# A change to a kernel

A Trainium2 kernel in raw Bass. Each change is traced through the code before it is run; then its result is given, and at the end why.

## The inputs

From the reference program:

~~~python
D_MODEL = 1024
BATCH = 1
SEQ = 256
DEPTH = 2
CHUNK = 64
WINDOW = 128
WINDOW_CHUNKS = WINDOW // CHUNK
EPS = 1e-6
NEG_INF = -1e30
N_Q_HEADS = 8
N_KV_HEADS = 2
HEAD_DIM = 64
ATTN_WIDTH = N_Q_HEADS * HEAD_DIM
KV_WIDTH = N_KV_HEADS * HEAD_DIM
GLA_HEADS = 4
GLA_WIDTH = D_MODEL - ATTN_WIDTH
GLA_HEAD_V = GLA_WIDTH // GLA_HEADS
GLA_KEY_WIDTH = GLA_WIDTH // 2
GLA_HEAD_K = GLA_KEY_WIDTH // GLA_HEADS
GATE_RANK = 16
GATE_TAU = 16.0
D_FF = 2816
IN_COLS = ATTN_WIDTH + 2 * KV_WIDTH + 2 * GLA_KEY_WIDTH + GLA_WIDTH + GATE_RANK + GLA_WIDTH
kernel_name = "hymba_swa_sink_gla_macaron"
_drawn_inputs = setup_inputs
def setup_inputs(seed: int = 0) -> dict:
    key = jax.random.key(seed)
    ks = jax.random.split(key, 24)
    nrm = lambda k, shape, scale: jax.random.normal(k, shape, jnp.float32) * scale
    gain = lambda k, shape: 1.0 + 0.02 * jax.random.normal(k, shape, jnp.float32)
    L, D, F = DEPTH, D_MODEL, D_FF
    return {
        "x": jax.random.normal(ks[0], (BATCH, SEQ, D), jnp.float32),
        "ffn1_norm": gain(ks[1], (L, D)),
        "ffn1_w_gate": nrm(ks[2], (L, D, F), D ** -0.5),
        "ffn1_w_up": nrm(ks[3], (L, D, F), D ** -0.5),
        "ffn1_w_down": nrm(ks[4], (L, F, D), F ** -0.5),
        "mix_norm": gain(ks[5], (L, D)),
        "w_in": nrm(ks[6], (L, D, IN_COLS), D ** -0.5),
        "attn_sinks": nrm(ks[7], (L, N_Q_HEADS), 0.5),
        "attn_out_norm": gain(ks[8], (L, ATTN_WIDTH)),
        "gla_gate_up": nrm(ks[9], (L, GATE_RANK, GLA_KEY_WIDTH), GATE_RANK ** -0.5),
        "gla_gate_bias": nrm(ks[10], (L, GLA_KEY_WIDTH), 0.1),
        "gla_out_norm": gain(ks[11], (L, GLA_HEAD_V)),
        "w_out": nrm(ks[12], (L, D, D), D ** -0.5),
        "ffn2_norm": gain(ks[13], (L, D)),
        "ffn2_w_gate": nrm(ks[14], (L, D, F), D ** -0.5),
        "ffn2_w_up": nrm(ks[15], (L, D, F), D ** -0.5),
        "ffn2_w_down": nrm(ks[16], (L, F, D), F ** -0.5),
        "final_norm": gain(ks[17], (D,)),
    }
def setup_inputs(seed=0):
    import zlib
    import numpy as np
    out = dict(_drawn_inputs(seed))
    spreads = {}
    factors = {'ffn1_norm': 3.634,
     'attn_out_norm': 13.384,
     'gla_gate_bias': 2.728,
     'gla_out_norm': 20.429,
     'ffn2_norm': 6.114,
     'final_norm': 8.248,
     'attn_sinks': 4.845}
    for name, (base, spread) in spreads.items():
        noise = np.random.default_rng([zlib.crc32(name.encode()), seed]).standard_normal(out[name].shape)
        drawn = base * np.exp(spread * noise) if base else spread * noise
        out[name] = __import__('jax').numpy.asarray(drawn.astype(out[name].dtype))
    for name, factor in factors.items():
        out[name] = (out[name] * factor).astype(out[name].dtype)
    return out
~~~

## The kernel

This version passes the check below. Parts that the changes do not touch are left out, as marked.

~~~python
from contextlib import ExitStack
import concourse.bass as bass
from concourse import mybir
F32 = mybir.dt.float32
F32R = mybir.dt.float32r
I32 = mybir.dt.int32
ALU = mybir.AluOpType
ACT = mybir.ActivationFunctionType
AX = mybir.AxisListType
P = 128
SEQ = 256
D = 1024
DEPTH = 2
KT = D // P
TT = SEQ // P
FF = 2816
UC = 256
GROUPS = FF // UC
FT = UC // P
CHUNK = 64
NCH = SEQ // CHUNK
HEADS = 8
HD = 64
GH = 4
DK = 64
RANK = 16
TAU = 16.0
EPS = 1e-6
SLOT = KT * UC
WIDE = UC + RANK
C_Q, C_K = 0, 512
C_QG, C_KG, C_VG, C_RG = 768, 1024, 1280, 1808
G_MIX, G_FFN2, G_NEXT = 0, KT, 2 * KT
G_ATT = 3 * KT
G_BIAS = G_ATT + 4
G_GLA = G_BIAS + 2
G_SINK = G_GLA + 1
G_UP = G_SINK + HEADS
NPAR = G_UP + 256
SEEN = 320
K_DIST, K_MASK, K_ID = 0, SEEN, SEEN + P
NCST = K_ID + P
FU = 3 * GROUPS
MU = 15
LU = 2 * FU + MU
FFN_TURN = (0, (FU + MU) // 3)
MIX_TURN = FU // 3
TURNS = LU // 3
FIRST = [(0,), (1,), (2, 3), (4, 5), (6, 7)]
LAST = len(FIRST) - 1
QUEUED = 2
WO_K = [(0,), (1,), (2, 3), (4,), (5,), (6, 7)]
WIDTH = [SLOT, KT * WIDE] + [SLOT] * 7 + [D * len(ks) for ks in WO_K]
(M_KV, M_V1, M_Q0, M_Q1, M_QG, M_KG, M_V0, M_R0, M_R1, M_WO) = range(10)
PAIRED = [M_Q0, M_Q1, M_WO, M_WO + 1, M_WO + 2]
STEP = 32
STACK = 3 * STEP
BLOCKS = ((1, 64, 192), (0, 256, 128))
ST = 1
WARM = 11
SETS = 6
KEEP = 10
ENDS = [(0, 2), (2, 4), (4, 5), (5, 6), (6, 8)]
RS = 8
MAGIC = float(0x5F3759DF)
def head(s):
    return s // 2 + 4 * (s % 2)
def trunk(nc, xt, par_d, gain0_d, cst_d, fg, fu, fd, w_in, w_out, out):
    ctx = ExitStack()
    with ctx:
        def sb(name, shape, dt=F32):
            return ctx.enter_context(nc.sbuf_tensor(name, shape, dt))
        def sem(name):
            return ctx.enter_context(nc.semaphore(name))
# ... lines 75 to 88 left out
        cst = sb("cst", [P, NCST])
# ... lines 90 to 123 left out
        S = sb("S", [P, HEADS, 3 * P])
        PT = sb("PT", [P, HEADS, 3 * P])
# ... lines 126 to 128 left out
        L = sb("L", [P, HEADS, 2])
# ... lines 130 to 132 left out
        AT = sb("AT", [P, 8, P])
        Sta = sb("Sta", [P, 3, 2, P])
        sg = sb("sg", [P, 4, SEQ])
        at32 = work[:, 0:4, :]
        o_tok = work[:, 4:8, :].rearrange("p (t a) c -> p t (a c)", t=TT)
        o_sq = sq[:, 4:8, :].rearrange("p (t a) c -> p t (a c)", t=TT)
        sg_tok = sg[:, :, :].rearrange("p (t a) c -> p t (a c)", t=TT)
        def o_tile(tt, h):
            return ps[1 + h % 2][:, tt * UC + h // 2 * P:tt * UC + (h // 2 + 1) * P]
        at_parts = h_parts[:, :, :, :].rearrange("p (a b) f t -> p a (b f) t", a=2)
        mixhi = [at_parts[:, 0, k, :] for k in range(4)] + [xhi[:, k, :] for k in range(4, KT)]
        mixlo = [at_parts[:, 1, k, :] for k in range(4)] + [xlo[:, k, :] for k in range(4, KT)]
        ps = [ctx.enter_context(nc.psum_tensor(f"ps{i}", [P, 512], F32)) for i in range(8)]
        acc = [ps[4 + i][:, :].rearrange("p (m t) -> p m t", m=2) for i in range(4)]
        def tiles(bank):
            return ps[bank][:, :].rearrange("p (m t) -> p m t", m=2)
        def split_views(slot, width, halves):
            r, h, lo = raw[:, slot, 0:width], whi[:, slot, 0:width], wlo[:, slot, 0:width]
            if halves:
                r = r.rearrange("p (h n c) -> p h n c", h=2, c=HD)
                h, lo = (w.rearrange("p (n h c) -> p h n c", h=2, c=HD) for w in (h, lo))
            return r, h, lo
        ident = cst[:, K_ID:K_ID + P]
        dist = cst[:, K_DIST:K_DIST + SEEN]
        mask = cst[:, K_MASK:K_MASK + P].bitcast(I32)
# ... lines 158 to 170 left out
        s_cst = sem("cst_loaded")
# ... lines 172 to 218 left out
        def first_piece(q, u, ks, signal):
            w, c = ((fg[0], 0), (fu[0], 0), (fg[0], UC), (fu[0], UC))[u]
            q.dma_start(raw[:, u % 3, ks[0] * UC:(ks[-1] + 1) * UC].rearrange("p (k c) -> p k c", k=len(ks)),
                        w[0, ks[0] * P:(ks[-1] + 1) * P, c:c + UC].rearrange("(k p) c -> p k c", p=P)
                        ).then_inc(signal, 16)
        @block.sync
        def _(sp):
            def load(slot, turn, src, width, shape):
                sp.wait_ge(lo_done, 3 * turn + slot - 2)
                sp.sem_inc(waits_met, 1)
                dst = raw[:, slot, 0:width]
                if shape:
                    dst = dst.rearrange(*shape[0], **shape[1])
                sp.dma_start(dst, src).then_inc(loaded[slot], 16)
            by_k = (("p (k c) -> p k c",), dict(k=KT))
            by_f = (("p (k c) -> p k c",), dict(k=FT))
            def up_unit(w, l, g):
                return w[bass.ds(l, 1), :, bass.ds(g * UC, UC)].rearrange("a (k p) c -> p (a k) c", p=P)
            def down_unit(w, l, g):
                return w[bass.ds(l, 1), bass.ds(g * UC, UC), :].rearrange("a (k p) c -> p (a k) c", p=P)
            def group0(f, l, turn):
                load(0, turn, up_unit(fg[f], l, 0), SLOT, by_k)
                load(1, turn, up_unit(fu[f], l, 0), SLOT, by_k)
            def group(f, l, g, turn):
                load(2, turn + g - 1, up_unit(fg[f], l, g), SLOT, by_k)
                load(0, turn + g, up_unit(fu[f], l, g), SLOT, by_k)
                load(1, turn + g, down_unit(fd[f], l, g - 1), SLOT, by_f)
# ... lines 246 to 252 left out
            for p in range(KT // 2):
                if p + 1 < LAST:
                    sp.wait_ge(lo_piece, 3 * (p + 1) + 1)
                else:
                    sp.wait_ge(lo_done, 1)
                sp.sem_inc(waits_met, 1)
                first_piece(sp, 3, (2 * p, 2 * p + 1), s_fourth[p])
            for l in range(DEPTH):
# ... lines 261 to 267 left out
                if l:
                    sp.wait_ge(up_step, 2 * l)
                else:
                    sp.wait_ge(s_set, SETS)
                sp.sem_inc(waits_met, 1)
# ... lines 273 to 282 left out
                for i in range(MU):
# ... lines 284 to 286 left out
                    elif i in PAIRED:
                        if i in (M_Q0, M_Q1):
                            c = C_Q + (i - M_Q0) * P
                            dst = raw[:, i % 3, 0:SLOT].rearrange("p (h k c) -> p h k c", h=2, k=KT)
                            halves = [(dst[:, h], wi[:, :, c + h * 4 * HD:c + h * 4 * HD + P]) for h in range(2)]
                        else:
                            ks = WO_K[i - M_WO]
                            wo = w_out[bass.ds(l, 1), 0:512, :].rearrange("a (h j p) c -> h p (a j) c", h=2, p=HD)
                            halves = [(raw[HD * h:HD * h + HD, i % 3, 0:WIDTH[i]].rearrange(
                                "p (k c) -> p k c", k=len(ks)), wo[h, :, ks[0]:ks[-1] + 1, :]) for h in range(2)]
                        sp.wait_ge(lo_done, 3 * (tm + i // 3) + i % 3 - 2)
# ... lines 298 to 300 left out
                        continue
                    else:
                        ks = WO_K[i - M_WO]
                        shape = (("p (k c) -> p k c",), dict(k=len(ks)))
# ... lines 305 to 321 left out
        def _(pe):
            def three(o, w_hi, w_lo, x_hi, x_lo, start, stop):
                pe.matmul(o, w_hi, x_hi, start=start, stop=False, skip_group_check=True)
                pe.matmul(o, w_hi, x_lo, start=False, stop=False, skip_group_check=True)
                return pe.matmul(o, w_lo, x_hi, start=False, stop=stop, skip_group_check=True)
            def split_ready(slot, turn):
                pe.wait_ge(lo_done, 3 * turn + slot + 1)
            def weights(slot, k, per, a, n):
                return (whi[:, slot, k * per + a:k * per + a + n], wlo[:, slot, k * per + a:k * per + a + n])
            def sum_of(m, alone):
                return tiles(2)[:, 0, :] if alone and m == KT - 1 else acc[m // 2][:, m % 2, :]
            def up_tile(o, slot, ft):
                for k in range(KT):
                    w_hi, w_lo = weights(slot, k, UC, ft * P, P)
                    last = three(o, w_hi, w_lo, xhi[:, k, :], xlo[:, k, :], k == 0, k == KT - 1)
                return last
            def up(slot, turn, bank):
                split_ready(slot, turn)
                for ft in range(FT):
                    last = up_tile(tiles(bank)[:, ft, :], slot, ft)
                last.then_inc(unit_done, 1)
            def down(slot, turn, hb, first, alone=False, halves=False):
                if halves:
                    pe.wait_ge(half_split, 1)
                else:
                    split_ready(slot, turn)
                for ft in range(FT):
                    if halves and ft:
                        split_ready(slot, turn)
                    for m in range(KT):
                        w_hi, w_lo = weights(slot, ft, D, m * P, P)
                        last = three(sum_of(m, alone), w_hi, w_lo, hhi[hb][:, ft, :], hlo[hb][:, ft, :],
                                     first and ft == 0 and (m % 2 == 0 or (alone and m == KT - 1)), False)
                last.then_inc(unit_done, 1)
            def finish(slot, turn, per_k, x_hi, x_lo):
                split_ready(slot, turn)
                for m in range(KT):
                    for n, (h, lo) in enumerate(zip(x_hi, x_lo)):
                        w_hi, w_lo = weights(slot, n, per_k, m * P, P)
                        last = three(sum_of(m, False), w_hi, w_lo, h, lo, False, n == len(x_hi) - 1)
                    if m == KT - 1:
                        last.then_inc(unit_done, 1)
                    elif m % 2:
                        last.then_inc(acc_pair, 1)
            def finish_two(turn, grp):
                def add(m, slot, ft, stop=False):
                    w_hi, w_lo = weights(slot, ft, D, m * P, P)
                    return three(sum_of(m, True), w_hi, w_lo, hhi[slot - 1][:, ft, :], hlo[slot - 1][:, ft, :], False, stop)
                split_ready(1, turn)
                for m in range(KT):
                    add(m, 1, 0)
                for ms in ((0, 1), (2, 3), (4, 5), (6,), (7,)):
                    for m in ms:
                        last = add(m, 1, 1)
                    if ms[0] == 0:
                        pe.wait_ge(hlo_done, grp + GROUPS)
                        split_ready(2, turn)
                    elif ms[0] == KT - 1:
                        last.then_inc(unit_done, 1)
                    for m in ms:
                        add(m, 2, 0)
                        last = add(m, 2, 1, stop=True)
                    last.then_inc(unit_done if ms[0] == KT - 1 else acc_pair, 1)
            def square_sums(v):
                pe.wait_ge(sqsum_done, v + 1)
                for t in range(TT):
                    last = pe.matmul(ps[3][:, t:t + 1], sqsum[:, t * P:(t + 1) * P], ones[:, 0:1],
                                     start=True, stop=True, skip_group_check=True)
                last.then_inc(ss_done, 1)
            def spread(o, call, y, n):
                pe.wait_ge(rs_step, RS * (call + 1))
                for i in range(n):
                    last = pe.transpose(o[i // 4][:, i % 4 * P:(i % 4 + 1) * P], y[:, i:i + 1].to_broadcast([P, P]), ident)
                return last
            def half_rows(bank):
                for _ in range(2):
                    pe.matmul(ps[bank][:, 0:P], ident[0:HD, :], ident[0:HD, :],
                              start=True, stop=True, skip_group_check=True)
            def spread_r(call, y):
                spread([ps[3][:, 256:512]], call, y, TT).then_inc(rb_ps, 1)
            def up_pairs(bank, slot, v):
                for p in range(KT // 2):
                    for ft in range(FT):
                        for k in (2 * p, 2 * p + 1):
                            if ft == 0:
                                pe.wait_ge(xlo_done, KT * v + k + 1)
                            w_hi, w_lo = weights(slot, k, UC, ft * P, P)
                            last = three(tiles(bank)[:, ft, :], w_hi, w_lo, xhi[:, k, :], xlo[:, k, :],
                                         k == 0 and ft == 0, k == KT - 1)
                last.then_inc(unit_done, 1)
            def piece_hi(u, p, bank):
                if p < LAST:
                    pe.wait_ge(hi_piece, 3 * p + u + 1)
                else:
                    pe.wait_ge(hi_done, u + 1)
                for k in FIRST[p]:
                    for ft in range(FT):
                        pe.matmul(tiles(bank)[:, ft, :], weights(u, k, UC, ft * P, P)[0], xhi[:, k, :],
                                  start=k == 0 and ft == 0, stop=False, skip_group_check=True)
            def piece_lo(u, p, bank):
                for k in FIRST[p]:
                    pe.wait_ge(xlo_done, k + 1)
                    for ft in range(FT):
                        pe.matmul(tiles(bank)[:, ft, :], weights(u, k, UC, ft * P, P)[0], xlo[:, k, :],
                                  start=False, stop=False, skip_group_check=True)
                if p < LAST:
                    pe.wait_ge(lo_piece, 3 * p + u + 1)
                else:
                    split_ready(u, 0)
                for k in FIRST[p]:
                    for ft in range(FT):
                        last = pe.matmul(tiles(bank)[:, ft, :], weights(u, k, UC, ft * P, P)[1], xhi[:, k, :],
                                         start=False, stop=k == KT - 1, skip_group_check=True)
                if p == LAST:
                    last.then_inc(unit_done, 1)
                elif u == 0:
                    last.then_inc(first_free, 1)
            def first_units():
                for p in range(len(FIRST)):
                    piece_hi(0, p, 2)
                    if p < 2:
                        piece_hi(1, p, 7)
                    piece_lo(0, p, 2)
                    if p == LAST:
                        square_sums(0)
                    if p >= 2:
                        piece_hi(1, p, 7)
                    piece_hi(2, p, 0)
                    piece_lo(1, p, 7)
                    if p == LAST:
                        pe.wait_ge(s_cst, 16)
                        spread_r(0, rs_y)
                        half_rows(5)
                    piece_lo(2, p, 0)
                for p in range(KT // 2):
                    if p < KT // 2 - 1:
                        pe.wait_ge(lo_piece, 3 * LAST + p + 1)
                    else:
                        split_ready(0, 1)
                    for ft in range(FT):
                        for k in (2 * p, 2 * p + 1):
                            w_hi, w_lo = weights(0, k, UC, ft * P, P)
                            last = three(tiles(1)[:, ft, :], w_hi, w_lo, xhi[:, k, :], xlo[:, k, :],
                                         k == 0 and ft == 0, k == KT - 1)
                last.then_inc(unit_done, 1)
            def begin_ffn(v, t):
                split_ready(0, t)
                up_pairs(2, 0, v)
                split_ready(1, t)
                pe.wait_ge(resid_up, 4 * (v + 1))
                up_tile(tiles(7)[:, 0, :], 1, 0)
                square_sums(v)
                up_tile(tiles(7)[:, 1, :], 1, 1).then_inc(unit_done, 1)
            def ffn(f, l):
                t = l * TURNS + FFN_TURN[f]
                v = 3 * l + 2 * f
                grp = (2 * l + f) * GROUPS
                if l == 0 and f == 0:
                    first_units()
                else:
                    split_ready(2, t)
                    up_tile(tiles(0)[:, 0, :], 2, 0)
                    spread_r(5 * l + 4 * f, rs_y)
                    up_tile(tiles(0)[:, 1, :], 2, 1).then_inc(unit_done, 1)
                    up(0, t + 1, 1)
                pe.wait_ge(hlo_done, grp + 1)
                if f:
                    pe.wait_ge(resid_up, 4 * (3 * l + 3))
                else:
                    pe.wait_ge(resid_up, 4 * (3 * l + 1))
                alone = f == 1 and l == DEPTH - 1
                down(1, t + 1, 0, True, alone, l == 0 and f == 0)
                if l == 0 and f == 0:
                    half_rows(3)
                with pe.Fori(2, GROUPS - alone) as g:
                    pe.wait_ge(a_done, grp + g)
                    up(2, t + g - 1, 0)
                    pe.wait_ge(u_done, grp + g)
                    up(0, t + g, 1)
                    pe.wait_ge(hlo_done, grp + g)
                    down(1, t + g, 0, False, alone)
                if alone:
                    g = GROUPS - 1
                    pe.wait_ge(a_done, grp + g)
                    up(2, t + g - 1, 0)
                    pe.wait_ge(u_done, grp + g)
                    up(0, t + g, 1)
                    pe.wait_ge(hlo_done, grp + g)
                    finish_two(t + g, grp)
                    return
                pe.wait_ge(hlo_done, grp + GROUPS)
                finish(2, t + GROUPS - 1, D, [hhi[1][:, i, :] for i in range(FT)],
                       [hlo[1][:, i, :] for i in range(FT)])
            def project(i, t, o, between=None):
                slot, turn = i % 3, t + i // 3
                split_ready(slot, turn)
                for ft in range(FT):
                    last = up_tile(o[:, ft, :], slot, ft)
                    if ft == 0 and between:
                        between()
                last.then_inc(unit_done, 1)
            def project_tokens(i, t, outs, between=None):
                slot, turn = i % 3, t + i // 3
                split_ready(slot, turn)
                per = WIDTH[i] // KT
                for tt in range(TT):
                    for k in range(KT):
                        w_hi, w_lo = weights(slot, k, per, 0, per)
                        x = slice(tt * P, (tt + 1) * P)
                        last = three(outs[tt], xhi[:, k, x], xlo[:, k, x], w_hi, w_lo, k == 0, k == KT - 1)
                    if tt == 0 and between:
                        between()
                last.then_inc(unit_done, 1)
            def scores(s, l):
                j, b, bank = s // 2, HD * (s % 2), 4 + s % 4
                if s >= 4:
                    pe.wait_ge(S_ev, HEADS * l + s - 3)
                for t, a, n in BLOCKS:
                    last_key = (t + 1) * P
                    last = pe.matmul(ps[bank][:, a:a + n], qT[b:b + HD, j, t * P:(t + 1) * P],
                                     kv[b:b + HD, 0, last_key - n:last_key],
                                     start=True, stop=True, skip_group_check=True)
                last.then_inc(sc_ps, 1)
            def turn_probs(s, l):
                bank = 5 + s % 3
                pe.wait_ge(pn_done, HEADS * l + s + 1)
                if s < 3:
                    pe.wait_ge(S_ev, HEADS * (l + 1))
                else:
                    pe.wait_ge(pt_ev, HEADS * l + s - 2)
                for b in range(3):
                    last = pe.transpose(ps[bank][:, b * P:(b + 1) * P], S[:, s, b * P:(b + 1) * P], ident)
                last.then_inc(pt_ps, 1)
            def mix(l):
                t = l * TURNS + MIX_TURN
                v = 3 * l + 1
                ev = l + 1
                split_ready(0, t)
                up_pairs(0, 0, v)
# ... lines 561 to 563 left out
                def rank_tokens():
                    pe.wait_ge(rb_done, v + 1)
                    pe.wait_ge(lr_hi, 2 * ev)
                    pe.wait_ge(lr_lo, ev)
                    for tt in range(TT):
                        last = pe.transpose(ps[3][0:STACK, tt * P:(tt + 1) * P], lr_tok[:, tt, :], ident)
                    last.then_inc(lr_ps, 1)
                project(M_Q0, t, tiles(7), rank_tokens)
                pe.wait_ge(kv_ev, ev)
                pe.wait_ge(lr_ev, ev)
                for tt in range(TT):
                    last = pe.transpose(ps[3][:, tt * P:(tt + 1) * P], kv[:, 1, tt * P:(tt + 1) * P], ident)
                last.then_inc(vt_ps, 1)
                pe.wait_ge(up_step, 2 * ev)
                for j in range(2):
                    last = pe.matmul(tiles(4)[:, j, :], up_w[:, j * P:(j + 1) * P], glr[:, :],
                                     start=True, stop=True, skip_group_check=True)
                last.then_inc(logit_ps, 1)
                project(M_Q1, t, tiles(0))
# ... lines 583 to 597 left out
                for j in range(2):
                    for tt in range(TT):
                        for h in (2 * j, 2 * j + 1):
                            b, c = DK * (h % 2), (2 * j + tt) * P
                            last = pe.matmul(ps[3 + h % 2][:, c:c + P], ke[b:b + DK, j, tt * P:(tt + 1) * P],
                                             qe[b:b + DK, j, tt * P:(tt + 1) * P],
                                             start=True, stop=True, skip_group_check=True)
                            if j == 1 and tt == TT - 1:
                                last.then_inc(A_ps, 1)
                pe.wait_ge(qg_ev, ev)
                pe.wait_ge(kend_done, ev)
                for j in range(2):
                    for tt in range(TT):
                        last = pe.transpose(ps[1][:, (2 * j + tt) * P:(2 * j + tt + 1) * P],
                                            kend[:, j, tt * P:(tt + 1) * P], ident)
                last.then_inc(ket_ps, 1)
                for s in range(HEADS):
                    turn_probs(s, l)
                for j in range(4):
                    bank = (7, 5)[j // 2]
                    pe.wait_ge(pt_ev, HEADS * l + max(2 * j + 2, (6, 7)[j // 2]))
                    for s in (2 * j, 2 * j + 1):
                        b = HD * (s % 2)
                        o = tiles(bank)[b:b + HD, j % 2, :]
                        pe.matmul(o[:, 0:P], va[:, 0, b:b + HD], PT[:, s, 2 * P:3 * P],
                                  start=True, stop=True, skip_group_check=True)
                        pe.matmul(o[:, P:2 * P], va[:, 0, b:b + HD], PT[:, s, 0:P],
                                  start=True, stop=False, skip_group_check=True)
                        last = pe.matmul(o[:, P:2 * P], va[:, 1, b:b + HD], PT[:, s, P:2 * P],
                                         start=False, stop=True, skip_group_check=True)
                    if j % 2:
                        last.then_inc(pv_ps, 1)
                pe.wait_ge(ket_ev, ev)
                pe.wait_ge(v_ev, 4 * ev)
                pe.wait_ge(pt_ev, HEADS * ev)
                pe.sem_inc(waits_met, 1)
                for c in range(3):
                    if c == 1:
                        pe.wait_ge(A_ev, 2 * ev)
                        pe.sem_inc(waits_met, 1)
                    for h in range(GH):
                        j, b, r = h // 2, DK * (h % 2), CHUNK * (c % 2)
                        o = ps[(6, 4, 6)[c]][b:b + DK, (c // 2 * 2 + j) * P:(c // 2 * 2 + j + 1) * P]
                        last = pe.matmul(o, ket[r:r + CHUNK, 2 * j + c // 2, b:b + DK],
                                         vg[r:r + CHUNK, c // 2, h * P:(h + 1) * P],
                                         start=True, stop=True, skip_group_check=True)
                last.then_inc(upd_ps, 1)
                def attention_sums():
                    pe.wait_ge(asum_done, ev)
                    for tt in range(TT):
                        last = pe.matmul(ps[3][:, tt:tt + 1], sqsum_a[:, tt * P:(tt + 1) * P], ones[:, 0:1],
                                         start=True, stop=True, skip_group_check=True)
                    last.then_inc(ass_done, 1)
                project_tokens(M_R0, t, [ps[0][:, 0:UC], ps[0][:, UC:2 * UC]], attention_sums)
                pe.wait_ge(kg_ev, ev)
                for tt in range(TT):
                    for h in range(GH):
                        pe.matmul(o_tile(tt, h), AT[:, 4 * (h % 2) + 2 * (h // 2) + tt, :], vg[:, tt, h * P:(h + 1) * P],
                                  start=tt == 0 and h < 2, stop=False, skip_group_check=True)
                spread([ps[3][:, 256:512]], 5 * l + 2, rs_y, TT).then_inc(rA_ps, 1)
                pe.wait_ge(st_done, 5 * ev)
                for c in range(1, NCH):
                    for h in range(GH):
                        j, b, r = h // 2, DK * (h % 2), CHUNK * (c % 2)
                        last = pe.matmul(o_tile(c // 2, h)[r:r + CHUNK, :], qe[b:b + DK, j, c * CHUNK:(c + 1) * CHUNK],
                                         Sta[b:b + DK, c - 1, j, :], start=False, stop=True, skip_group_check=True)
                        if c == NCH - 1 and h >= 2:
                            last.then_inc(o_ps, 1)
                pe.wait_ge(sg_done, 4 * l + 2)
                project_tokens(M_R1, t, [ps[0][:, 0:UC], ps[0][:, UC:2 * UC]])
                pe.wait_ge(at_ev, 2 * ev)
                for i in range(M_WO, MU - 1):
                    slot, turn = i % 3, t + i // 3
                    split_ready(slot, turn)
                    ks = WO_K[i - M_WO]
                    if ks[0] < 4:
                        pe.wait_ge(mlo_done, 4 * l + 1 + ks[0] // 2)
                    else:
                        pe.wait_ge(mlo_done, 4 * l + 3)
                    for n, k in enumerate(ks):
                        for m in range(KT):
                            w_hi, w_lo = weights(slot, n, D, m * P, P)
                            last = three(acc[m // 2][:, m % 2, :], w_hi, w_lo, mixhi[k], mixlo[k],
                                         k == 0 and m % 2 == 0, False)
                    last.then_inc(unit_done, 1)
                    if i == M_WO + 1:
                        pe.wait_ge(og_done, 2 * ev)
                        for h in range(GH):
                            for tt in range(TT):
                                last = pe.transpose(ps[3 * (h // 2)][:, (h % 2 * TT + tt) * P:(h % 2 * TT + tt + 1) * P],
                                                    o_tok[:, tt, h * P:(h + 1) * P], ident)
                            if h % 2:
                                last.then_inc(og_ps, 1)
                        half_rows(1)
                pe.wait_ge(mlo_done, 4 * ev)
                i, ks = MU - 1, WO_K[-1]
                finish(i % 3, t + i // 3, D, [mixhi[k] for k in ks], [mixlo[k] for k in ks])
            pe.sem_inc(unit_done, ST)
            pe.wait_ge(s_set, 1)
            for _ in range(WARM):
                pe.matmul(ps[3][:, 0:P], ones[:, :], ones[:, :], start=True, stop=True, skip_group_check=True)
            pe.wait_ge(s_set, SETS)
            for l in range(DEPTH):
                ffn(0, l)
                mix(l)
                begin_ffn(3 * l + 2, l * TURNS + FFN_TURN[1])
                ffn(1, l)
                if l < DEPTH - 1:
                    begin_ffn(3 * (l + 1), (l + 1) * TURNS)
            def column_sums(squares, first=False, last=False):
                for t in range(TT):
                    done = pe.matmul(ps[3][:, t:t + 1], squares[:, t * P:(t + 1) * P], ones[:, 0:1],
                                     start=first and t == 0, stop=last, skip_group_check=True)
                return done
            def tile_sums(m, **flags):
                pe.wait_ge(sq_done, 2 * (3 * DEPTH - 1) + m - 2)
                return column_sums(sq[:, m, :], **flags)
            tile_sums(6, first=True)
            pe.wait_ge(sqsum_done, 3 * DEPTH + 1)
            column_sums(sqsum[:, :])
            tile_sums(7, last=True).then_inc(ss_done, 1)
            for _ in range(KEEP):
                pe.transpose(ps[1][:, 0:P], ident, ident)
            spread_r(5 * DEPTH, rs_y)
            spread([ps[0]], 5 * DEPTH, rs_y, TT).then_inc(rb_ps, 1)
        @block.scalar
        def _(act):
            def split_hi(slot, turn, width=SLOT, halves=False):
                act.wait_ge(loaded[slot], 16 * (turn if slot else turn - 1))
                act.wait_ge(unit_done, ST + 3 * turn + slot - 2)
                r, h, _ = split_views(slot, width, halves)
                nc.scalar.activation(h, r, ACT.Copy).then_inc(hi_done, 1)
            def first_hi(u, p):
                act.wait_ge(s_piece[u][p], 16)
                c = slice(FIRST[p][0] * UC, (FIRST[p][-1] + 1) * UC)
                nc.scalar.activation(whi[:, u, c], raw[:, u, c], ACT.Copy
                                     ).then_inc(hi_piece if p < LAST else hi_done, 1)
            def fourth_hi(p):
                act.wait_ge(s_fourth[p], 16)
                if p + 1 < LAST:
                    act.wait_ge(first_free, p + 2)
                else:
                    act.wait_ge(unit_done, ST + 1)
                c = slice(2 * p * UC, (2 * p + 2) * UC)
                nc.scalar.activation(whi[:, 0, c], raw[:, 0, c], ACT.Copy
                                     ).then_inc(hi_piece if p < KT // 2 - 1 else hi_done, 1)
            def half_hi(ft):
                act.wait_ge(loaded[1], 16)
                act.wait_ge(unit_done, ST + 2)
                c = slice(ft * D, (ft + 1) * D)
                nc.scalar.activation(whi[:, 1, c], raw[:, 1, c], ACT.Copy).then_inc(hi_done if ft else half_up, 1)
            def gains(v, gain):
                for p in range(KT // 2):
                    act.wait_ge(resid_up, 4 * v + p + 1)
                    for m in (2 * p, 2 * p + 1):
                        nc.scalar.activation(xhi[:, m, :], resid[:, m, :], ACT.Copy,
                                             scale=gain[:, m:m + 1]).then_inc(xhi_done, 1)
            def squares():
                for half in range(2):
                    four = slice(4 * half, 4 * half + 4)
                    nc.scalar.activation(sq[:, four, :], resid[:, four, :], ACT.Square).then_inc(sq_done, 1)
            def silu(n):
                act.wait_ge(a_done, n + 1)
                nc.scalar.activation(s32[:, :, :], a32[:, :, :], ACT.Silu).then_inc(silu_done, 1)
            def h_hi(hb, n, turn=None):
                act.wait_ge(h_done, n + 1)
                if turn is not None:
                    act.wait_ge(unit_done, ST + 3 * turn + 2)
                nc.scalar.activation(hhi[hb][:, :, :], h32[:, :, :], ACT.Copy).then_inc(hhi_done, 1)
            def ffn(f, l, after):
                t = l * TURNS + FFN_TURN[f]
                grp = (2 * l + f) * GROUPS
                if l or f:
                    split_hi(0, t + 1)
                    split_hi(1, t + 1)
                    silu(grp)
                    h_hi(0, grp)
                else:
                    silu(0)
                    half_hi(0)
                    h_hi(0, 0)
                    half_hi(1)
                with act.Fori(1, GROUPS - 1) as g:
                    split_hi(2, t + g)
                    silu(grp + g)
                    split_hi(0, t + g + 1)
                    h_hi(0, grp + g, t + g)
                    split_hi(1, t + g + 1)
                g = GROUPS - 1
                split_hi(2, t + g)
                silu(grp + g)
                h_hi(1, grp + g)
                after()
            def mix(l):
                t = l * TURNS + MIX_TURN
                ev = l + 1
                def split_mix(i):
                    if i in PAIRED:
                        in_slot = [u for u in PAIRED if u % 3 == i % 3]
                        act.wait_ge(half_loaded[i % 3], 16 * (len(in_slot) * l + in_slot.index(i) + 1))
                    split_hi(i % 3, t + i // 3, WIDTH[i], halves=i in (M_Q0, M_Q1))
                def v_out(i, outs):
                    act.wait_ge(unit_done, ST + 3 * t + i + 1)
                    h = UC * (i == M_V1)
                    for tt in range(TT):
                        nc.scalar.activation(vg[:, tt, h:h + UC], outs[tt], ACT.Copy, scale=rcol[:, tt:tt + 1]
                                             ).then_inc(v_ev, 1)
# ... lines 805 to 834 left out
                def exps(half):
                    act.wait_ge(nm_done, 2 * l + half + 1)
                    for s in range(4 * half, 4 * half + 4):
                        for tt, a, n in BLOCKS:
                            e = nc.scalar.activation(S[:, s, a:a + n], S[:, s, a:a + n], ACT.Exp,
                                                     bias=nm[:, s, tt:tt + 1], accum_out=L[:, s, tt:tt + 1])
                        e.then_inc(exp_done, 1)
                    act.wait_ge(ds_done, 2 * l + half + 1)
                    nc.scalar.activation(es[:, 4 * half:4 * half + 4, :], ds[:, 4 * half:4 * half + 4, :],
                                         ACT.Exp).then_inc(es_done, 1)
                def probs_out(s):
                    act.wait_ge(pt_ps, HEADS * l + s + 1)
                    nc.scalar.copy(PT[:, s, :], ps[5 + s % 3][:, 0:3 * P]).then_inc(pt_ev, 1)
# ... lines 848 to 864 left out
                def gate_out(i):
                    act.wait_ge(unit_done, ST + 3 * t + i + 1)
                    c = UC * (i == M_R1)
                    for tt in range(TT):
                        nc.scalar.activation(sg_tok[:, tt, c:c + UC], ps[0][:, tt * UC:(tt + 1) * UC], ACT.Silu,
                                             scale=rcol[:, tt:tt + 1]).then_inc(sg_done, 1)
# ... lines 871 to 876 left out
                for p in range(2):
                    act.wait_ge(o_ps, 2 * l + p + 1)
                    for h in (p, p + 2):
                        for tt in range(TT):
                            e = nc.scalar.activation(o_sq[:, tt, h * P:(h + 1) * P], o_tile(tt, h), ACT.Square,
                                                     accum_out=osum[:, GH * tt + h:GH * tt + h + 1])
                    e.then_inc(osq_done, 1)
                gate_out(M_R1)
# ... lines 885 to 910 left out
                def to_mixer():
                    split_hi(0, t0 + MIX_TURN, WIDTH[0])
                    split_hi(1, t0 + MIX_TURN, WIDTH[1])
                    act.wait_ge(s_par, 16 * (l + 1))
                    gains(3 * l + 1, par[:, G_MIX:G_MIX + KT])
# ... lines 916 to 923 left out
                def to_next():
                    if l < DEPTH - 1:
                        split_hi(0, t0 + TURNS)
                        split_hi(1, t0 + TURNS)
                        gains(3 * l + 3, par[:, G_NEXT:G_NEXT + KT])
                        split_hi(2, t0 + TURNS)
                        squares()
                ffn(1, l, to_next)
            v = 3 * DEPTH
            def scaled(m):
                nc.scalar.activation(work[:, m, :], resid[:, m, :], ACT.Copy,
                                     scale=par[:, G_NEXT + m:G_NEXT + m + 1]).then_inc(scaled_done, 1)
# ... lines 936 to 948 left out
        def _(dve):
            def split_lo(slot, turn, width=SLOT, halves=False):
                dve.wait_ge(hi_done, 3 * turn + slot + 1)
                r, h, lo = split_views(slot, width, halves)
                nc.vector.tensor_tensor(lo, r, h.bitcast(F32), ALU.subtract).then_inc(lo_done, 1)
            def gain_lo(v, m, gain):
                dve.wait_ge(xhi_done, KT * v + m + 1)
                nc.vector.scalar_tensor_tensor(out=xlo[:, m, :], in0=resid[:, m, :], scalar=gain[:, m:m + 1],
                                               in1=xhi[:, m, :].bitcast(F32), op0=ALU.mult, op1=ALU.subtract
                                               ).then_inc(xlo_done, 1)
            def first_lo(u, p):
                if p < LAST:
                    dve.wait_ge(hi_piece, 3 * p + u + 1)
                else:
                    dve.wait_ge(hi_done, u + 1)
                c = slice(FIRST[p][0] * UC, (FIRST[p][-1] + 1) * UC)
                nc.vector.tensor_tensor(wlo[:, u, c], raw[:, u, c], whi[:, u, c].bitcast(F32), ALU.subtract
                                        ).then_inc(lo_piece if p < LAST else lo_done, 1)
            def fourth_lo(p):
                if p < KT // 2 - 1:
                    dve.wait_ge(hi_piece, 3 * LAST + p + 1)
                else:
                    dve.wait_ge(hi_done, 4)
                c = slice(2 * p * UC, (2 * p + 2) * UC)
                nc.vector.tensor_tensor(wlo[:, 0, c], raw[:, 0, c], whi[:, 0, c].bitcast(F32), ALU.subtract
                                        ).then_inc(lo_piece if p < KT // 2 - 1 else lo_done, 1)
            def half_lo(ft):
                if ft:
                    dve.wait_ge(hi_done, 5)
                else:
                    dve.wait_ge(half_up, 1)
                c = slice(ft * D, (ft + 1) * D)
                nc.vector.tensor_tensor(wlo[:, 1, c], raw[:, 1, c], whi[:, 1, c].bitcast(F32), ALU.subtract
                                        ).then_inc(lo_done if ft else half_split, 1)
            def residual(v, last_unit, scale, gain):
                for p in range(KT // 2):
                    if p < 3:
                        dve.wait_ge(acc_pair, 3 * (v - 1) + p + 1)
                    else:
                        dve.wait_ge(unit_done, ST + last_unit + 1)
                    x = resid[:, 2 * p:2 * p + 2, :]
# ... lines 990 to 999 left out
                def then(k, ins):
                    ins.then_inc(rs_step, 1)
                    if k < RS:
                        dve.wait_ge(rs_step, base + k)
# ... lines 1004 to 1016 left out
            def add_eps(o, x, y, count):
                return nc.vector.scalar_tensor_tensor(out=o, in0=x, scalar=EPS * count / P, in1=y,
                                                      op0=ALU.add, op1=ALU.add)
            def norm_r(v, call, y):
                dve.wait_ge(ss_done, v + 1)
                rsqrt(call, ps[3][:, 0:TT], TT, D, y[:, 0:TT])
            def flat(a, b):
                return sq[:, a:b, :].rearrange("p m t -> p (m t)")
            def sum_squares(v, steps):
                dve.wait_ge(sq_done, 2 * v)
                nc.vector.tensor_tensor(flat(0, 4), flat(0, 4), flat(4, 8), ALU.add).then_inc(sum_step, 1)
                dve.wait_ge(sum_step, steps + 1)
                nc.vector.tensor_tensor(flat(0, 2), flat(0, 2), flat(2, 4), ALU.add).then_inc(sum_step, 1)
                dve.wait_ge(sum_step, steps + 2)
                add_eps(sqsum[:, :], sq[:, 0, :], sq[:, 1, :], D).then_inc(sqsum_done, 1)
            def norm_b(v):
                dve.wait_ge(rb_ps, v + 1)
                nc.vector.tensor_copy(rB[:, :], ps[3][:, 256:512]).then_inc(rb_done, 1)
            def r_tiles(n):
                return rB[:, :].unsqueeze(1).to_broadcast([P, n, SEQ])
            def gate_out(n, unit, bank=0):
                dve.wait_ge(unit_done, ST + unit + 1)
                nc.vector.tensor_tensor(a32[:, :, :], tiles(bank), r_tiles(2), ALU.mult).then_inc(a_done, 1)
            def up_out(n, unit, bank=1):
                dve.wait_ge(unit_done, ST + unit + 1)
                nc.vector.tensor_tensor(u32[:, :, :], tiles(bank), r_tiles(2), ALU.mult).then_inc(u_done, 1)
                dve.wait_ge(u_done, n + 1)
                dve.wait_ge(silu_done, n + 1)
                nc.vector.tensor_tensor(h32[:, :, :], s32[:, :, :], u32[:, :, :], ALU.mult).then_inc(h_done, 1)
            def h_lo(hb, n):
                dve.wait_ge(hhi_done, n + 1)
                nc.vector.tensor_tensor(hlo[hb][:, :, :], h32[:, :, :], hhi[hb][:, :, :].bitcast(F32),
                                        ALU.subtract).then_inc(hlo_done, 1)
            def stacked_weights(l):
                dve.wait_ge(s_up, 48 * (l + 1))
                if l:
                    dve.wait_ge(logit_ps, l)
                nc.vector.tensor_copy(up_w[:, :], up32[:, :]).then_inc(up_step, 1)
                dve.wait_ge(up_step, 2 * l + 1)
                low = slice(2 * STEP, STACK)
                nc.vector.tensor_tensor(up_w[low, :], up32[low, :], up_w[low, :].bitcast(F32),
                                        ALU.subtract).then_inc(up_step, 1)
            def ffn(f, l, v, after):
                t = l * TURNS + FFN_TURN[f]
                grp = (2 * l + f) * GROUPS
                if l or f:
                    norm_r(v, 5 * l + 4 * f, rs_y)
                    split_lo(0, t + 1)
                    norm_b(v)
                    dve.wait_ge(rb_done, v + 1)
                    gate_out(grp, 3 * t, 2)
                    up_out(grp, 3 * t + 1, 7)
                    split_lo(1, t + 1)
                    h_lo(0, grp)
                else:
                    fourth_lo(0)
                    norm_r(0, 0, rs_y)
                    fourth_lo(1)
                    norm_b(0)
                    dve.wait_ge(rb_done, 1)
                    gate_out(0, 0, 2)
                    fourth_lo(2)
                    up_out(0, 1, 7)
                    fourth_lo(3)
                    h_lo(0, 0)
                    half_lo(0)
                    half_lo(1)
                with dve.Fori(1, GROUPS - 1) as g:
                    split_lo(2, t + g)
                    gate_out(grp + g, 3 * (t + g) - 1)
                    split_lo(0, t + g + 1)
                    up_out(grp + g, 3 * (t + g))
                    h_lo(0, grp + g)
                    split_lo(1, t + g + 1)
                g = GROUPS - 1
                split_lo(2, t + g)
                gate_out(grp + g, 3 * (t + g) - 1)
                up_out(grp + g, 3 * (t + g))
                h_lo(1, grp + g)
                if f == 0:
                    stacked_weights(l)
                after()
            def mix(l):
# ... lines 1100 to 1102 left out
                def split_mix(i):
                    split_lo(i % 3, t + i // 3, WIDTH[i], halves=i in (M_Q0, M_Q1))
                def done(i):
                    dve.wait_ge(unit_done, ST + 3 * t + i + 1)
# ... lines 1107 to 1122 left out
                nc.vector.tensor_copy(glr[:, :], ps[3][0:STACK, 0:SEQ]).then_inc(lr_ev, 1)
                def q_out(half, bank):
                    nc.vector.scalar_tensor_tensor(out=qT[:, 2 * half:2 * half + 2, :], in0=tiles(bank),
                                                   scalar=HD ** -0.5, in1=r_tiles(2), op0=ALU.mult, op1=ALU.mult
                                                   ).then_inc(q_ev, 1)
                done(M_Q0)
# ... lines 1129 to 1132 left out
                def biased(s):
                    dve.wait_ge(sc_ps, HEADS * l + s + 1)
                    nc.vector.scalar_tensor_tensor(out=S[:, s, 64:384], in0=dist, scalar=2.0 ** -(head(s) + 1),
                                                   in1=ps[4 + s % 4][:, 64:384], op0=ALU.mult, op1=ALU.add
                                                   ).then_inc(S_ev, 1)
# ... lines 1138 to 1245 left out
                for tt in range(TT):
                    for h in range(GH):
                        c = slice(h * P, (h + 1) * P)
                        e = nc.vector.scalar_tensor_tensor(out=o_tok[:, tt, c], in0=o_tile(tt, h),
                                                           scalar=rs_y[:, GH * tt + h:GH * tt + h + 1],
                                                           in1=sg_tok[:, tt, c], op0=ALU.mult, op1=ALU.mult)
                    e.then_inc(og_done, 1)
# ... lines 1253 to 1293 left out
                def to_mixer():
                    split_lo(0, t0 + MIX_TURN, WIDTH[0])
                    dve.wait_ge(s_par, 16 * (l + 1))
                    residual(3 * l + 1, 3 * (t0 + MIX_TURN) - 1, 0.5, par[:, G_MIX:G_MIX + KT])
                    split_lo(1, t0 + MIX_TURN, WIDTH[1])
                def to_next():
                    if l < DEPTH - 1:
                        split_lo(0, t0 + TURNS)
                        residual(3 * l + 3, 3 * (t0 + TURNS) - 1, 0.5, par[:, G_NEXT:G_NEXT + KT])
                        split_lo(1, t0 + TURNS)
                        sum_squares(3 * l + 3, 7 * l + 8)
                        split_lo(2, t0 + TURNS)
# ... lines 1306 to 1313 left out
            v = 3 * DEPTH
            def last_residual(a, b, bank):
                x = resid[:, a:b, :]
                nc.vector.scalar_tensor_tensor(out=x, in0=tiles(bank)[:, 0:b - a, :], scalar=0.5, in1=x,
                                               op0=ALU.mult, op1=ALU.add).then_inc(resid_up, 1)
            for p in range(3):
# ... lines 1320 to 1339 left out
        def _(pool):
            def add(o, a, b):
                return nc.gpsimd.tensor_tensor(o, a, b, ALU.add)
            def flat(a, b):
                return sq[:, a:b, :].rearrange("p m t -> p (m t)")
            pool.wait_ge(sq_done, 2 * (3 * DEPTH - 1) + 2)
            add(flat(2, 4), flat(0, 2), flat(2, 4)).then_inc(pool_sum, 1)
# ... lines 1347 to 1355 left out
def _layouts(a):
    import numpy as np
    def tiles(g):
        return np.ascontiguousarray(g.reshape(-1, P).T)
    x = np.ascontiguousarray(a["x"][0].T.reshape(KT, P, SEQ).transpose(1, 0, 2))
    par = np.zeros((DEPTH, P, NPAR), np.float32)
    for l in range(DEPTH):
        par[l, :, G_MIX:G_MIX + KT] = tiles(a["mix_norm"][l])
        par[l, :, G_FFN2:G_FFN2 + KT] = tiles(a["ffn2_norm"][l])
        par[l, :, G_NEXT:G_NEXT + KT] = tiles(a["ffn1_norm"][l + 1] if l + 1 < DEPTH else a["final_norm"])
        att = a["attn_out_norm"][l].reshape(2, 4, HD)
        par[l, :, G_ATT:G_ATT + 4] = att.transpose(0, 2, 1).reshape(P, 4)
        par[l, :, G_BIAS:G_BIAS + 2] = tiles(a["gla_gate_bias"][l])
        par[l, :, G_GLA] = a["gla_out_norm"][l]
        par[l, :, G_SINK:G_SINK + HEADS] = a["attn_sinks"][l][[head(s) for s in range(HEADS)]][None, :]
        par[l, 0:RANK, G_UP:G_UP + 256] = a["gla_gate_up"][l]
    return x, par, tiles(a["ffn1_norm"][0])
def _constants():
    import numpy as np
    c = np.zeros((P, NCST), np.float32)
    for tt, a, n in BLOCKS:
# ... lines 1377 to 1383 left out
    c[:, K_ID:K_ID + P] = i[:, None] == i[None, :]
    return c
def kernel(**inputs):
    import numpy as np
# ... lines 1388 to 1396 left out
    ap = {n: nc.dram_tensor(f"in_{n}", v.shape, F32, kind="ExternalInput").ap() for n, v in arrays.items()}
    out = nc.dram_tensor("out_x", (P, KT, SEQ), F32, kind="ExternalOutput").ap()
# ... lines 1399 to 1401 left out
    y = np.asarray(r.results[0]["out_x"])
    return np.ascontiguousarray(y.transpose(1, 0, 2).reshape(D, SEQ).T)[None]
~~~

## The check

Each version is built for the chip and then run in the instruction-level simulator with its race detector on. The run must end, and the outputs must be finite and agree with the reference within bounds. A version can fail by a data race, a semaphore race, a deadlock, NaN or inf, wrong values, a read of memory that it has not written, or a refusal by the build. The simulator fills memory that was never written with NaN and refuses most reads of bytes that still belong to an earlier tile.

## Change 1, to the kernel above

~~~diff
--- before.py
+++ after.py
@@ -393,10 +393,13 @@
                 for i in range(n):
                     last = pe.transpose(o[i // 4][:, i % 4 * P:(i % 4 + 1) * P], y[:, i:i + 1].to_broadcast([P, P]), ident)
                 return last
-            def half_rows(bank):
-                for _ in range(2):
-                    pe.matmul(ps[bank][:, 0:P], ident[0:HD, :], ident[0:HD, :],
-                              start=True, stop=True, skip_group_check=True)
+            def by_halves(o, x):
+                for a in (HD, 0):
+                    last = pe.transpose(o[:, a:a + HD], x[a:a + HD, :], ident[a:a + HD, a:a + HD])
+                return last
+            def short_rows(bank):
+                pe.matmul(ps[bank][:, 0:1], ident[0:HD, :], ident[0:HD, 0:1],
+                          start=True, stop=True, skip_group_check=True)
             def spread_r(call, y):
                 spread([ps[3][:, 256:512]], call, y, TT).then_inc(rb_ps, 1)
             def up_pairs(bank, slot, v):
@@ -444,6 +447,7 @@
                     piece_lo(0, p, 2)
                     if p == LAST:
                         square_sums(0)
+                        short_rows(5)
                     if p >= 2:
                         piece_hi(1, p, 7)
                     piece_hi(2, p, 0)
@@ -451,7 +455,6 @@
                     if p == LAST:
                         pe.wait_ge(s_cst, 16)
                         spread_r(0, rs_y)
-                        half_rows(5)
                     piece_lo(2, p, 0)
                 for p in range(KT // 2):
                     if p < KT // 2 - 1:
@@ -471,6 +474,7 @@
                 pe.wait_ge(resid_up, 4 * (v + 1))
                 up_tile(tiles(7)[:, 0, :], 1, 0)
                 square_sums(v)
+                short_rows(5)
                 up_tile(tiles(7)[:, 1, :], 1, 1).then_inc(unit_done, 1)
             def ffn(f, l):
                 t = l * TURNS + FFN_TURN[f]
@@ -491,8 +495,6 @@
                     pe.wait_ge(resid_up, 4 * (3 * l + 1))
                 alone = f == 1 and l == DEPTH - 1
                 down(1, t + 1, 0, True, alone, l == 0 and f == 0)
-                if l == 0 and f == 0:
-                    half_rows(3)
                 with pe.Fori(2, GROUPS - alone) as g:
                     pe.wait_ge(a_done, grp + g)
                     up(2, t + g - 1, 0)
@@ -684,11 +686,14 @@
                         pe.wait_ge(og_done, 2 * ev)
                         for h in range(GH):
                             for tt in range(TT):
-                                last = pe.transpose(ps[3 * (h // 2)][:, (h % 2 * TT + tt) * P:(h % 2 * TT + tt + 1) * P],
-                                                    o_tok[:, tt, h * P:(h + 1) * P], ident)
+                                o = ps[3 * (h // 2)][:, (h % 2 * TT + tt) * P:(h % 2 * TT + tt + 1) * P]
+                                x = o_tok[:, tt, h * P:(h + 1) * P]
+                                if h == GH - 1 and tt == TT - 1:
+                                    last = by_halves(o, x)
+                                else:
+                                    last = pe.transpose(o, x, ident)
                             if h % 2:
                                 last.then_inc(og_ps, 1)
-                        half_rows(1)
                 pe.wait_ge(mlo_done, 4 * ev)
                 i, ks = MU - 1, WO_K[-1]
                 finish(i % 3, t + i // 3, D, [mixhi[k] for k in ks], [mixlo[k] for k in ks])
~~~

### Trace

1. The hunks, in order.
 - Hunk 1 removes `half_rows(bank)` (two K=64 matmuls into `ps[bank][:, 0:128]`). It adds `by_halves(o, x)`, two 64-row transposes into the column halves of `o`, and `short_rows(bank)`, one K=64 matmul into `ps[bank][:, 0:1]` that reads `ident`.
 - Hunk 2, `first_units`: `short_rows(5)` after `square_sums(0)` at p == LAST.
 - Hunk 3: `half_rows(5)` after `spread_r(0, rs_y)` is gone.
 - Hunk 4, `begin_ffn`: `short_rows(5)` between `square_sums(v)` and the second `up_tile` into bank 7.
 - Hunk 5: `half_rows(3)` after the first `down` is gone.
 - Hunk 6, `mix`, at i == M_WO + 1: the last output transpose (h = 3, tt = 1) becomes `by_halves` into `ps[3][:, 384:512]`, and `half_rows(1)` is gone.

2. Operands of `short_rows`. Stationary is `ident[0:64, :]` (K=64, M=128), moving is `ident[0:64, 0:1]` (N=1), and output is [128, 1] fp32 in PSUM. Both operands start at SBUF partition 0. `square_sums` already issues N=1 matmuls with `ones[:, 0:1]`. The shapes agree and TensorE writes only PSUM, so legality is settled.

3. Values from `by_halves`. For a = 64: `x[64:128, :]` is [64, 128], the identity block is `ident[64:128, 64:128]` and the output is `o[:, 64:128]`, which is x's rows 64..127 transposed. For a = 0: rows 0..63 go to `o[:, 0:64]`. Together they cover all 128 columns of `o`. The last returned instruction is the a = 0 half, and it carries `og_ps`. Matmuls complete in program order, so the increment covers the first half too. Values are right.

4. Bank 5 in `first_units`. At p = 4 (LAST), units 0, 1 and 2 accumulate in banks 2, 7 and 0. The fourth unit uses bank 1, and `square_sums` uses bank 3. Does anything live in bank 5? `acc[1]` is bank 5, first written by `down(..., True, ...)` with m = 2, `start` true, later on the same queue. That start clears the bits left by `short_rows`. The destination is free.

5. Source in `first_units`. `ident = cst[:, K_ID:K_ID + P]`, filled by a DMA that signals `s_cst`. The new order at p = 4 is:
 `piece_lo(0, p, 2)`, `square_sums(0)`, `short_rows(5)`, `piece_hi(1, p, 7)`, `piece_hi(2, p, 0)`, `piece_lo(1, p, 7)`, `pe.wait_ge(s_cst, 16)`, `spread_r(0, rs_y)`.
 The old helper stood after the `s_cst` wait. The new one stands before it. Does an earlier wait on PE cover the constant?

6. PE waits before that point, in order:
 - `s_set >= 1` and `s_set >= SETS`, the set-up count of 6. WARM matmuls read only `ones`.
 - `hi_piece` for p < 4, then `hi_done >= 1`: ScalarE copies of `raw`, gated by `s_piece[u][p]`.
 - `xlo_done >= k + 1`: `gain_lo` on VectorE, gated by `xhi_done`, inputs `resid`, the gain and `xhi`.
 - `lo_piece`, then `split_ready(0, 0)`, meaning `lo_done >= 1`: `first_lo` on `raw` and `whi`.
 - `sqsum_done >= 1`: the sum of `sq` into `sqsum` on VectorE.
 None of these printed producers reads `cst` or waits on `s_cst`. The sections that issue the `cst` load and start the ScalarE and VectorE streams are left out, so an indirect wait there cannot be excluded. The printed wait `pe.wait_ge(s_cst, 16)`, just ahead of what used to be the first use of `ident`, suggests that PE had no earlier cover.

7. Could queue placement order it? If the constant were queued behind the x and weight pieces, or on another queue, those pieces' semaphores would not prove the constant landed. The Trainium skill's DMA page says that completion is not FIFO per issuing engine and that only the full count of 16 means all data landed. So on the printed lines the read of `ident[0:64, :]` and the DMA write of `cst` are unordered. The result in `ps[5][:, 0:1]` is discarded by step 4, so output values would not show it; the race detector would.

8. `begin_ffn`, first call v = 2 (after `mix(0)`). `pe.wait_ge(resid_up, 4 * (v + 1))` = 12 precedes. Residual p = 1 reads bank 5 and is counted there, so VectorE has finished with `acc[1]` before `short_rows(5)`. The next writer is `down` with start at m = 2, on PE. `ident` was waited for long before. For v = 3 and v = 5 the counts are 16 and 24, with the same structure. This closes.

9. Removed helpers. `half_rows(3)`, `half_rows(1)` and `half_rows(5)` held no wait and no increment, and their output columns had no reader. In `first_units` the wait `s_cst` remains for `spread_r`. No ordering is lost by the removals themselves.

10. `by_halves` and row tiles. The a = 64 half has K = 64 on partitions 64..127, row tile 64; the a = 0 half is row tile 0. Both write all 128 partitions of bank 3, back to back. Is that permitted? The Trainium skill's PSUM page says that different row tiles cannot access the same bank at the same time, that software must synchronise them, and that overlapping writes raise a collision. The tiling part of the TensorE page has matmuls on distinct row groups starting about 4 ns apart. There is no wait or full-height matmul between the two halves.

11. Comparison with other K=64 work. `scores` uses bank `4 + s % 4` with b = 64·(s % 2): bank parity tracks the row tile. `ps[3 + h % 2]` with b = DK·(h % 2) does the same. `o_tile` for the state terms uses bank 1 + h % 2 with that same b. The state updates use banks (6, 4, 6) for r = 0, 64, 0. Within each of these groups row tiles 0 and 64 keep to separate banks; `by_halves` alone mixes them back to back. This is a second hazard, a PSUM bank conflict, if the simulator models it.

12. Weighing. The unguarded `ident` read comes first, in the opening units. It fails as a data race unless an omitted line orders `s_cst` before `sqsum_done` or an earlier signal. A NaN report or an unwritten-read report is possible if the constant lands late, but the missing order is present on every schedule. The bank-3 row-tile pair in `mix` falls in the same class. The forecast is a failure by data race.

Verdict before the run: it fails with a data race (chance of passing: 10 in 100).

### Result

The version failed with a data race.

~~~text
RaceCondition: Single-core race (core 0)
READ(cst) without proper synchronization with prior op WRITE(cst) that updates cst_loaded to 16, but this READ only waited on cst_loaded >= 0. The prior op is SDMA packets on HWDGE queue of SP (qSPDynamicHW) engines 0,1,2,3,4,5,6,7,8,9,10,11,12,13,14,15 (#19 on engine 0).
Prior Instruction I-71 :  SP DMACopy out=[dt.float32@cst_set:[[576, 128], [1, 576]]] in=[dt.float32@in_cst_set:[[576, 128], [1, 576]]] queue=qSPDynamicHW mode=Copy oob_is_err=True cce_op=AluOpType.bypass single_packet=False ant_dge_precooked=True  update:S[cst_loaded]+=16
Current Instruction I-598 :  PE Matmult out=[dt.float32@ps5_set:[[512, 128], [1, 1]]] in=[dt.float32@cst_set+448:[[576, 64], [1, 1]], dt.float32@cst_set+448:[[576, 64], [1, 128]]] start_tensor_calc=True stop_tensor_calc=True tile_size=(64, 128) tile_position=(0, 0) 
~~~

## Trying a fix

Steps 5 to 7 found it: I-598 is `short_rows(5)` in `first_units`, with `cst_loaded` (`s_cst`) covered only to 0, against DMA I-71's 16. The existing wait must precede this first `ident` read; moving it keeps the matmul beside `square_sums(0)`. The other new `ident` reads come later.

~~~diff
--- before.py
+++ after.py
@@ -448,4 +448,5 @@
                     if p == LAST:
                         square_sums(0)
+                        pe.wait_ge(s_cst, 16)
                         short_rows(5)
                     if p >= 2:
@@ -454,5 +455,4 @@
                     piece_lo(1, p, 7)
                     if p == LAST:
-                        pe.wait_ge(s_cst, 16)
                         spread_r(0, rs_y)
                     piece_lo(2, p, 0)
~~~

The moved wait now covers `short_rows(5)` and, by queue order, `spread_r(0, rs_y)` and every later `ident` read. No count changes. A deadlock would need the constant load to depend on later PE work, which is unlikely, since the load is I-71. The main risk is the hidden second point of step 10: `by_halves` writes bank 3 from row tiles 64 and 0 with nothing between, a hazard on the chip that the check may or may not report. Chance of passing: 80 in 100.

The patched version failed with a data race.

~~~text
PsumBankConflict: PSUM bank conflict (core 0): PE WRITE(ps3) and the earlier PE WRITE(ps3) both use PSUM bank 3, partitions 0-31, and nothing orders them: the earlier instruction is PE instruction #2210 and engine PE is only synchronized with PE instructions through #2154. PSUM collision: two Tensor Engine matmuls from different row tiles (stationary operands at SBUF partitions 64 and 0, tiling mode 64x128) write the same PSUM bank quadrant (partitions 0-127 and 0-127) without ordering. The PE array runs different row tiles of one tiling mode concurrently; on trn2 this is NRT error 1004 (PSUM_COLLISION) at 4 or more fp32 columns per matmul and silently wrong sums at 1-2 columns. Order the two with a semaphore wait, or put them on different banks. (neuron-cc's scheduler fences such pairs, in a pass concourse does not run; Tile serializes the accesses to each PSUM bank.)
[cut]
~~~

### A second try, on top of the first

The `cst` race no longer shows; the first patch closed it, and the fault it hid now appears, as steps 10 and 11 suspected. In `mix`, `by_halves` transposes `x[64:128, :]` and then `x[0:64, :]` into `ps[3][:, 384:512]`. Both write all 128 partitions of bank 3, from row tiles 64 and 0, and the order of issue does not order them. The earlier write is PE instruction #2210, while PE is synchronised only through #2154. The message is cut after its advice. A repair can let the first half finish before the second starts. The destination is one tile whose reader is left out, so a separate bank would disturb that reader; a completion semaphore keeps address, values and the short last write. The other printed groups of 64-row work that step 11 lists each keep their row tiles in separate banks.

~~~diff
--- before.py
+++ after.py
@@ -170,4 +170,5 @@
         s_par = sem("par_loaded")
         s_cst = sem("cst_loaded")
+        half_turned = sem("half_turned")
         s_set = sem("buffers_set")
         s_keep = sem("keep_set")
@@ -394,8 +395,8 @@
                     last = pe.transpose(o[i // 4][:, i % 4 * P:(i % 4 + 1) * P], y[:, i:i + 1].to_broadcast([P, P]), ident)
                 return last
-            def by_halves(o, x):
-                for a in (HD, 0):
-                    last = pe.transpose(o[:, a:a + HD], x[a:a + HD, :], ident[a:a + HD, a:a + HD])
-                return last
+            def by_halves(o, x, count):
+                pe.transpose(o[:, HD:P], x[HD:P, :], ident[HD:P, HD:P]).then_inc(half_turned, 1)
+                pe.wait_ge(half_turned, count)
+                return pe.transpose(o[:, 0:HD], x[0:HD, :], ident[0:HD, 0:HD])
             def short_rows(bank):
                 pe.matmul(ps[bank][:, 0:1], ident[0:HD, :], ident[0:HD, 0:1],
@@ -690,5 +691,5 @@
                                 x = o_tok[:, tt, h * P:(h + 1) * P]
                                 if h == GH - 1 and tt == TT - 1:
-                                    last = by_halves(o, x)
+                                    last = by_halves(o, x, ev)
                                 else:
                                     last = pe.transpose(o, x, ident)
~~~

The increment sits on the row-tile-64 transpose, so the wait passes only once that write is complete. One increment per layer matches `ev`, 1 and then 2, and the second increment follows the first wait in PE order, so neither a semaphore race nor a deadlock arises. `og_ps` still marks the last half. Remaining risks are a semaphore shortage set by left-out lines, or another conflict that this one hid, such as `short_rows(5)` against later users of bank 5. Chance of passing: 88 in 100.

The patched version passed the check.

Both faults are cured in the simulator; the patched version was not run on a chip. The first wait now also holds back the pieces of units 1 and 2 that follow it, and the second gives up any overlap of the halves. Letting `short_rows` read `ones`, which PE has already waited for through `s_set`, would avoid the early wait; this was not run. That a separate bank would disturb the reader was a guess at left-out lines. Only the two patches together passed.

## Why change 1 failed

Two rules decide the case. By the Trainium skill's DMA page, the ordering a kernel author has is the completion semaphore: once the full count has arrived, the data has landed. Before the change, `half_rows(5)` stood behind `pe.wait_ge(s_cst, 16)`, and this protected its read of `ident`.

By the rule that step 10 cites, matmuls from different row tiles may not access one bank at the same time, and software must order them. Issue order on PE does not do that. Before the change, the last output transpose was one full-height instruction, and `half_rows` used row tile 0 alone.

The missing order on `cst` is real, but on a chip no output would likely suffer from it (not run). `ps[5][:, 0:1]` has no reader, and the first `down` overwrites it with `start` true at m = 2 before `acc[1]` is used. The row-tile fault is different: its columns are the real output of `by_halves`, and the message gives the error that trn2 raises for writes of this width.

The trace in hindsight. The forecast was right. Steps 5 and 6 decided the first failure. Step 6 left open whether omitted lines gave an indirect order, and the first message settles that they did not. Steps 10 and 11 found the second fault, which the first run did not reach. The run after the first patch reported it, so the simulator does model it.

To carry over. When an instruction is added or moved earlier on its queue, check that each operand's load is already waited for there to its full count, directly or through a wait on another engine that has waited for it, even if the instruction is a filler whose result is discarded. When TensorE instructions of one tiling mode on different row tiles write the same partitions of one PSUM bank, order them, for instance with a wait on the completion of the first or an explicit drain, or give them separate banks.
